# A change to a kernel

A Trainium2 kernel in raw Bass. Each change is traced through the code before it is run; then its result is given, and at the end why.

## The inputs

From the reference program:

~~~python
D_MODEL = 1024
BATCH = 1
SEQ = 256
DEPTH = 2
N_MIXERS = 2
N_LAYERS_A = (DEPTH + 1) // 2
N_LAYERS_B = DEPTH // 2
A_HEADS = 4
A_QK_DIM = D_MODEL // (2 * A_HEADS)
A_V_DIM = D_MODEL // A_HEADS
A_CHUNK = 128
A_HQ = A_HEADS * A_QK_DIM
A_HV = A_HEADS * A_V_DIM
A_IN_COLS = 2 * A_HQ + 2 * A_HV + 2 * A_HEADS
B_HEADS = 8
B_HEAD_DIM = D_MODEL // (2 * B_HEADS)
B_V_DIM = 2 * B_HEAD_DIM
B_ROT_DIM = B_HEAD_DIM // 4
ROPE_THETA = 500000.0
Q_BLOCK = 128
B_IN_COLS = 3 * D_MODEL
N_EXPERTS = 16
N_GROUPS = 4
EXPERTS_PER_GROUP = N_EXPERTS // N_GROUPS
TOP_K = 2
D_EXPERT = 512
MOE_BLOCK = 128
EPS = 1e-6
RW_HEADS = 8
RW_HEAD = 64
RW_DIM = RW_HEADS * RW_HEAD
RW_LORA_W = 64
RW_LORA_A = 64
RW_LORA_G = 128
RW_SPLITS = [RW_DIM, 2 * RW_DIM, 3 * RW_DIM, 3 * RW_DIM + RW_LORA_W,
             3 * RW_DIM + RW_LORA_W + RW_LORA_A]
SG_GROUPS = 4
SG_CHUNK = 128
SG_GROUP_DIM = 128
SG_DIM = SG_GROUPS * SG_GROUP_DIM
AB_IN_DIM = AB_SHIFT_DIM + 2 * SG_DIM
MLA_HEADS = 16
def setup_inputs(seed=0):
    out = dict(first_inputs(seed))
    for name, value in second_inputs(seed + 1).items():
        if name != "x":
            out[name + "_2"] = value
    return out
def setup_inputs(seed=0):
    import zlib
    import numpy as np
    out = dict(_drawn_inputs(seed))
    spreads = {}
    factors = {'a_h_norm': 3.146,
     'b_q_norm': 5.425,
     'b_k_norm': 7.773,
     'b_lam_k1': 2.699,
     'b_lam_k2': 3.351,
     'b_o_norm': 3.678,
     'rw_w2_2': 8.0,
     'rw_a0_2': 2.877,
     'rw_k_k_2': 8.0,
     'rw_k_a_2': 4.887,
     'rw_gn_g_2': 8.0,
     'rw_gn_b_2': 7.707,
     'sg_ln_g_2': 8.0,
     'sg_ln_b_2': 8.0,
     'sg_b_2': 2.749,
     'mla_q_norm_2': 8.0,
     'mla_kv_norm_2': 8.0,
     'moe_b_group_2': 8.0,
     'moe_b_expert_2': 8.0}
    for name, (base, spread) in spreads.items():
        noise = np.random.default_rng([zlib.crc32(name.encode()), seed]).standard_normal(out[name].shape)
        drawn = base * np.exp(spread * noise) if base else spread * noise
        out[name] = jnp.asarray(drawn.astype(out[name].dtype))
    for name, factor in factors.items():
        out[name] = (out[name] * factor).astype(out[name].dtype)
    return out
~~~

## The kernel

This version passes the check below. Parts that the changes do not touch are left out, as marked.

~~~python
from contextlib import ExitStack, contextmanager
import math
import numpy as np
import concourse.bass as bass
from concourse import mybir
F32 = mybir.dt.float32
I32 = mybir.dt.int32
ALU = mybir.AluOpType
ACT = mybir.ActivationFunctionType
AX_X = mybir.AxisListType.X
P = 128
D = 1024
KT = D // P
S = 256
TT = S // P
RING = 6
SLOT = 4096
BUF = 2048
# ... lines 19 to 28 left out
EPS_COL, LN_EPS_COL, GN_EPS_COL, ONE_COL, WARM_COL = 26, 27, 28, 29, 30
CAP = 64
NARROW = 32
FIXED = 2
MAXLEFT = 14
def shape_constants():
# ... lines 35 to 76 left out
    names, at, parts = {}, 0, []
# ... lines 78 to 81 left out
    return names, np.ascontiguousarray(np.concatenate(parts, axis=1))
# ... lines 83 to 109 left out
def stage(nc, tag, names):
    names = names.split()
    first = STAGE_SEM0 if STAGE_SEMS[0] != STAGE_SEM0 else STAGE_SEM_END - len(names)
    STAGE_SEMS[0] = first
    with ExitStack() as held:
        sems = [held.enter_context(nc.semaphore(f"{tag}_{n}", num=first + i)) for i, n in enumerate(names)]
        with nc.Block() as block:
            yield (block, *sems)
        nc.gpsimd.sem_clear(range(first, first + len(names)))
# ... lines 119 to 139 left out
class Chip:
    def __init__(self, nc, t, ctx, cnames):
        self.nc, self.t = nc, t
        def sb(name, shape, dt=F32):
            return ctx.enter_context(nc.sbuf_tensor(name, shape, dt))
        self.ring = sb("ring", [P, RING, SLOT])
        self.X = sb("X", [P, KT, S])
        self.H = sb("H", [P, KT, S])
        self.big = sb("scratch", [P, NBUF * BUF])
        self.B = [self.big[:, i * BUF:(i + 1) * BUF] for i in range(NBUF)]
        self.PS = ctx.enter_context(nc.psum_tensor("PS", [P, 8, BANK], F32))
        self.vec = sb("vec", [P, NVEC])
        self.mod = sb("mod", [P, 96])
        self.small = sb("small", [P, 64])
        self.route = sb("route", [P, 136 + S])
        self.later_in = ctx.enter_context(nc.semaphore("later_in"))
        self.later = 0
        self.left = sb("left", [1, 64], I32)
        self.act_rows = sb("act_rows", [P, 512])
        self.late = sb("late", [P, BUF])
        self.ada_win = self.late[:, 0:KT * 63].rearrange("p (k n) -> p k n", k=KT)
        self.ada_ones = sb("ada_ones", [P, 63])
        self.ident = sb("ident", [P, P])
        self.ones = sb("ones", [P, P])
        self.ones64 = sb("ones64", [P, P])
        self.consts = t["consts"]
        self.cnames = cnames
        self.slot_loaded = [ctx.enter_context(nc.semaphore(f"slot_loaded{i}")) for i in range(RING)]
        self.slot_free = [ctx.enter_context(nc.semaphore(f"slot_free{i}")) for i in range(RING)]
        self.plan = []
        self.used = 0
        self.spare_loaded = [ctx.enter_context(nc.semaphore(f"spare_loaded{i}")) for i in range(3)]
# ... lines 172 to 177 stand in the diff
    def v(self, name, j=0, w=1):
        at, _ = VCOL[name]
        return self.vec[:, at + j:at + j + w]
    def const(self, name):
        at, w = self.cnames[name]
        return self.consts[:, at:at + w]
    def row(self, name, j=0, w=None):
        at, ww = RCOL[name]
        w = ww if w is None else w
        return self.t["rows"][0:1, at + j:at + j + w].to_broadcast([P, w])
    def unit(self, u):
        _, a, b = self.plan[u].shape
        return self.ring[:, u % RING, 0:a * b].rearrange("p (a b) -> p a b", b=b)
    def loaded(self, eng, u):
        eng.wait_ge(self.slot_loaded[u % RING], 16 * (u // RING + 1))
    def freed(self, u):
        return self.slot_free[u % RING]
    def load(self, sp, v):
        if v >= len(self.plan) or v in self.dynamic:
            return
        if v >= RING:
            sp.wait_ge(self.slot_free[v % RING], v // RING)
        sp.dma_start(self.unit(v), self.plan[v]).then_inc(self.slot_loaded[v % RING], 16)
    def spare(self, i):
        x, at = self.spare_plan[self.spare_used][i]
# ... lines 203 to 208 left out
    def catch_up(self, sp, most=RING):
        for v in self.pending[:most]:
            self.load(sp, v)
        self.pending = self.pending[most:]
# ... lines 213 to 215 left out
def w_units(w, widths=None):
    k, n = w.shape
    v = w.rearrange("(k p) n -> p k n", p=P)
    out, at = [], 0
    widths = widths or [min(SLOT // (k // P), n)] * (n // min(SLOT // (k // P), n))
    for b in widths:
        out.append(v[:, :, at:at + b])
        at += b
    assert at == n
    return out
def project(C, tag, tiles, units, evict, on="act", nb=4, loads=(), late={}, late_evict=None,
# ... lines 227 to 233 left out
    with stage(nc, tag, "chain summed evicted late_evicted aside reply landed") as (
# ... lines 235 to 247 left out
        def gone(eng, i):
            if i in late:
                eng.wait_ge(late_evicted, sum(j in late for j in range(i + 1)))
            else:
                eng.wait_ge(evicted, sum(j not in late for j in range(i + 1)))
        @block.tensor
        def _(pe):
            seen = -1
            for i, (u, pairs, M, N) in enumerate(tiles):
                if i in tensor_at:
                    tensor_at[i](pe, aside, reply)
                if u is not None and u > seen:
                    C.loaded(pe, u0 + u)
                    seen = u
                if i >= nb:
                    gone(pe, i - nb)
                if late.get(i) is not None:
                    gone(pe, late[i]) if late[i] >= 0 else pe.wait_ge(aside, -late[i])
# ... lines 266 to 311 left out
def cm_tiles(C, u, x, cols=None, m=P, kt=KT, at=0):
    w = C.unit(C.used + u)
    cols = cols or w.shape[2] - at
    return [(u, [(w[:, k, at + j * m:at + (j + 1) * m], x[:, k, :]) for k in range(kt)], m, S)
            for j in range(cols // m)]
def tm_tiles(C, u, x, kt=KT, cols=slice(None)):
    w = C.unit(C.used + u)
    return [(u, [(x[:, k, tt * P:(tt + 1) * P], w[:, k, cols]) for k in range(kt)], P, w[:, 0, cols].free_size())
            for tt in range(TT)]
def norm(C, tag, src, groups, per, mat, n, eps, sq, out, post=None, affine=None, center=None, floor=None,
# ... lines 322 to 327 left out
    banks = groups // gb
# ... lines 329 to 447 left out
class Router:
    def __init__(self, outputs, groups, scores=None):
        self.outputs, self.groups, self.scores = outputs, groups, scores
# ... lines 451 to 458 left out
def modulated_norm(C, tag, gain, shift, scale, loads=(), before=None, ahead=(), router=None):
# ... lines 460 to 467 left out
def layer_norm(C, tag, src, g, b, loads=(), before=None, ahead=(), router=None, fill=None, fill_mid=None):
# ... lines 469 to 471 left out
def ada_unit(C, pe, at, u, last_u=23):
# ... lines 473 to 484 left out
        last = C.nc.vector.tensor_scalar(acc, w[:, k, :], c, None, ALU.mult) if k == 0 else \
# ... lines 486 to 491 left out
        last = C.nc.tensor.matmul(C.PS[:, bank, at + j:at + j + 1], fold[:, j * P:(j + 1) * P], C.ones[:, 0:1],
                                  start=True, stop=True)
# ... lines 494 to 498 left out
def begin(C):
    nc, t = C.nc, C.t
    rows = C.B[8][:, 512:1024]
    gain, shift, scale = C.v("norm1", 0, 8), C.mod[:, 0:8], C.mod[:, 8:16]
# ... lines 503 to 506 left out
    with stage(nc, "begin", names) as (block, chain, small_in, x_in, cleared, silu, windowed, squared, square_sum, logged,
# ... lines 508 to 524 left out
        def _(act):
# ... lines 526 to 533 left out
            nc.scalar.activation(r, C.PS[:, 0, 0:S], ACT.Ln, scale=1.0 / D, bias=C.small[:, EPS_COL:EPS_COL + 1]).then_inc(logged, 1)
            act.wait_ge(logged, 1)
            nc.scalar.activation(r, r, ACT.Exp, scale=-0.5).then_inc(root, 1)
            act.wait_ge(summed, 1)
            nc.scalar.copy(rows, C.PS[:, ADA_BANK, :]).then_inc(taken, 1)
# ... lines 539 to 542 left out
        def _(pe):
# ... lines 544 to 553 left out
            pe.wait_ge(taken, 1)
# ... lines 555 to 558 left out
        def _(dve):
# ... lines 560 to 570 left out
            for k in range(KT):
                nc.vector.scalar_tensor_tensor(C.H[:, k, :], C.X[:, k, :], gain[:, k:k + 1], r, ALU.mult, ALU.mult).then_inc(scaled, 1)
# ... lines 573 to 579 left out
            dve.sem_inc(modulated, 1)
            for k in range(1, KT, 2):
                nc.vector.tensor_scalar(C.H[:, k, :], C.H[:, k, :], a[:, k:k + 1], shift[:, k:k + 1], ALU.mult, ALU.add)
    C.used += FIRST
def add_residual(C, gate):
    def evict(dve, i, ps):
        return C.nc.vector.scalar_tensor_tensor(C.X[:, i, :], ps, gate[:, i:i + 1], C.X[:, i, :], ALU.mult, ALU.add)
    return evict
def add_alpha(C, dst):
# ... lines 589 to 601 stand in the diff
        while self.at < upto:
            t, k = divmod(self.at, KT)
            u, pairs, _ = self.tiles[t]
# ... lines 605 to 612 stand in the diff
            self.at += 1
    def made_in(self, slot):
        return len(self.tiles) * slot // self.slots
    def take(self, dve, made, taken, upto):
        while self.seen < upto:
            t = self.seen
            dve.wait_ge(made, t + 1)
            u, _, dst = self.tiles[t]
            if u != self.kept and (t + 1 == len(self.tiles) or self.tiles[t + 1][0] != u):
# ... lines 622 to 628 stand in the diff
    W = maps * 2 * P
    E = [buf[:, i * W:(i + 1) * W].rearrange("p (m k) -> p m k", m=maps) for i in range(4)]
    at = 4 * W
    PT = [buf[:, at + i * 2 * P:at + (i + 1) * 2 * P].rearrange("p (b q) -> p b q", b=2) for i in range(2)]
    at += 4 * P
    mx = [buf[:, at + 2 * i:at + 2 * i + maps] for i in range(4)]
# ... lines 635 to 654 stand in the diff
                    h, qb = items[i]
                    if i >= ahead:
                        pe.wait_ge(expd, i - ahead + 1)
                    for m in range(maps):
                        pairs = scores(h, m, qb, nks[i])
                        for k, (lhsT, rhs) in enumerate(pairs):
                            last = nc.tensor.matmul(C.PS[:, first[i % ahead] + m, 0:nks[i] * P], lhsT, rhs,
                                                    start=(k == 0), stop=(k == len(pairs) - 1))
                    last.then_inc(scored, 1)
                between(i)
                if 3 <= i < n + 3:
                    j = i - 3
                    pe.wait_ge(probs, j + 1)
                    if j >= 2:
                        pe.wait_ge(probs_T, j - 1)
                    for b in range(nks[j]):
                        last = nc.tensor.transpose(C.PS[:, 2 + j % 2, b * P:(b + 1) * P],
                                                   E[j % 4][:, 0, b * P:(b + 1) * P], C.ident[:, :])
                    last.then_inc(transposed, 1)
                between(i)
                if i >= 4:
# ... lines 676 to 687 stand in the diff
        @block.vector
        def _(dve):
            mark, need = marker(dve, chain)
            for i in range(n + 2):
                j = i - 2
                if i < n:
                    nk = nks[i]
                    dve.wait_ge(scored, i + 1)
# ... lines 696 to 698 left out
                if j >= 0:
                    e, s = E[j % 4], sm[j % 4]
                    w = nks[j] * P
                    dve.wait_ge(expd, j + 1)
                    inverse = mark(nc.vector.reciprocal(s, s))
                if i < n:
                    if causal:
                        need(masked)
                    if i >= 4:
                        dve.wait_ge(expd, i - 3)
                    top = mark(nc.vector.tensor_reduce(mx[i % 4], bank(i, 0, nk * P), AX_X, ALU.max))
                if j >= 0:
                    need(inverse)
                    if maps == 2:
                        second = mark(nc.vector.tensor_scalar(e[:, 1, 0:w], e[:, 1, 0:w], s[:, 1:2], lam, ALU.mult, ALU.mult))
                    else:
                        nc.vector.tensor_scalar(e[:, 0, 0:w], e[:, 0, 0:w], s[:, 0:1], None, ALU.mult).then_inc(probs, 1)
                if i < n:
                    need(top)
                    nc.vector.tensor_scalar(mx[i % 4], mx[i % 4], -scale, None, ALU.mult).then_inc(limit, 1)
                if j >= 0 and maps == 2:
                    need(second)
# ... lines 721 to 727 stand in the diff
            for i in range(n + 4):
                if 3 <= i < n + 3:
                    j = i - 3
                    act.wait_ge(transposed, j + 1)
                    if j >= 2:
                        act.wait_ge(pv_done, j - 1)
                    nc.scalar.copy(PT[j % 2][:, 0:nks[j], :],
                                   C.PS[:, 2 + j % 2, 0:nks[j] * P].rearrange("p (b q) -> p b q", q=P)).then_inc(probs_T, 1)
                if i >= 4:
                    j = i - 4
                    h, qb = items[j]
# ... lines 739 to 745 stand in the diff
                    if i >= 4:
                        act.wait_ge(transposed, i - 3)
                    for m in range(maps):
                        last = nc.scalar.activation(E[i % 4][:, m, 0:nks[i] * P], C.PS[:, first[i % ahead] + m, 0:nks[i] * P],
                                                    ACT.Exp, bias=mx[i % 4][:, m:m + 1], scale=scale,
                                                    accum_out=sm[i % 4][:, m:m + 1])
                    last.then_inc(expd, 1)
class MemoryValues:
    BANKS = (2, 3)
    def __init__(self, C, units, mem):
        self.C, self.units, self.mem = C, units, mem
        self.at = 0
    def keep(self):
        return self.C.ring[:, self.mem % RING, KT * S:].rearrange("p (t v) -> p t v", t=TT)
    def fill(self, pe, n):
        C, M = self.C, self.C.unit(self.mem)
        for self.at in range(self.at, self.at + n):
            t, k = divmod(self.at, KT)
            a, tt = divmod(t, TT)
            if self.at == 0:
                C.loaded(pe, self.mem)
            if k == 0 and tt == 0:
                C.loaded(pe, self.units[a])
            last = C.nc.tensor.matmul(C.PS[:, self.BANKS[tt], :], M[:, k, tt * P:(tt + 1) * P], C.unit(self.units[a])[:, k, :],
                                      start=(k == 0), stop=(k == KT - 1))
            if k == KT - 1:
                last.then_inc(C.values_made, 1)
        self.at += 1
    def take(self, act, t):
        C = self.C
        a, tt = divmod(t, TT)
        act.wait_ge(C.values_made, t + 1)
        C.nc.scalar.copy(self.keep()[:, tt, a * 512:(a + 1) * 512], C.PS[:, self.BANKS[tt], :])
        if tt == TT - 1:
            act.sem_inc(C.freed(self.units[a]), 1)
def tiles3(x, j0=0, n=KT):
    return x[:, j0 * S:(j0 + n) * S].rearrange("p (j t) -> p j t", t=S)
# ... lines 783 to 789 left out
DA_UNITS = "wawawawaww"
DA_OUT_UNITS = "wawaaa"
def mlstm(C):
    nc = C.nc
    Q, K_ = tiles3(C.B[0], 0, 4), tiles3(C.B[0], 4, 4)
    V = C.B[1].rearrange("p (t v) -> p t v", t=TT)
    O = tiles3(C.B[2])
# ... lines 797 to 804 left out
    at = [i for i, x in enumerate(ML_UNITS) if x == "w"]
    tiles = cm_tiles(C, at[0], C.H) + cm_tiles(C, at[1], C.H) + tm_tiles(C, at[2], C.H) + tm_tiles(C, at[3], C.H) \
# ... lines 807 to 822 left out
    def fold(dve, link, evicted, aside, reply, landed):
        for n, at in enumerate(fold_at):
            link(ada_fold(C, dve, link, at, FOLD[n]))
            dve.sem_inc(C.freed(at), 1)
            dve.sem_inc(aside, 1)
# ... lines 828 to 837 left out
    with stage(nc, "ml_gate", "chain abs_z log1p u_ready u_T rows_taken rows_T") as (
            block, chain, abs_z, log1p, u_ready, u_T, rows_taken, rows_T):
        @block.vector
        def _(dve):
# ... lines 842 to 846 left out
            dve.sem_inc(abs_z, 1)
# ... lines 848 to 891 left out
    with stage(nc, "ml_mix", names) as (block, chain, bcast, scored, lowered, expd, weighted, summed, abs_den, divided, gated,
                                        squared, square_sum, logged, root):
        @block.tensor
        def _(pe):
            def scores(h):
# ... lines 897 to 992 left out
    at = [i for i, x in enumerate(order) if x == "w"]
# ... lines 994 to 1016 left out
def diff_attention(C):
    nc = C.nc
    Q, K_ = tiles3(C.B[0]), tiles3(C.B[1])
    V = C.B[2].rearrange("p (t v) -> p t v", t=TT)
    O = tiles3(C.B[3])
    m = C.B[9]
    rot, mask, inv = m[:, 0:P], m[:, P:2 * P], m[:, 256:257]
# ... lines 1024 to 1026 left out
    lam = C.small[:, 16:24]
    at = [i for i, x in enumerate(DA_UNITS) if x == "w"]
    tiles = sum([cm_tiles(C, u, C.H) for u in at[0:4]], []) + tm_tiles(C, at[4], C.H) + tm_tiles(C, at[5], C.H)
# ... lines 1030 to 1036 left out
        a, tt = divmod(i - 16, 2)
# ... lines 1038 to 1042 left out
    def tables(dve, link, aside):
# ... lines 1044 to 1056 left out
        dve.sem_inc(aside, 1)
# ... lines 1058 to 1060 left out
    def sines(act, aside):
# ... lines 1062 to 1065 left out
        nc.scalar.activation(lam[:, 2:4], lam[:, 0:2], ACT.Exp).then_inc(aside, 1)
    R8 = tiles3(C.B[6])
# ... lines 1068 to 1073 left out
    with ExitStack() as held:
        squared, square_sum, logged, root, normed, scaled, turned, roped, folded, added_up = (
            held.enter_context(nc.semaphore(f"da_{n}")) for n in (
# ... lines 1077 to 1079 left out
        def log(act, c):
            act.wait_ge(square_sum, c + 1)
            nc.scalar.activation(chunks[c][3], two(4 + c % 2), ACT.Ln, bias=C.small[:, EPS_COL:EPS_COL + 1],
                                 scale=1.0 / 64).then_inc(logged, 1)
        def inverse_roots(act, cs):
            for c in cs:
                act.wait_ge(logged, c + 1)
                nc.scalar.activation(chunks[c][3], chunks[c][3], ACT.Exp, scale=-0.5).then_inc(root, 1)
# ... lines 1088 to 1118 left out
        def vector_part(dve, link, evicted, aside, reply, landed):
            dve.wait_ge(landed, 16 * len(diff_attention_loads(C)))
            tables(dve, link, aside)
            for n in range(4):
                link(ada_fold(C, dve, link, fold_at[n], HELD[n]))
                dve.sem_inc(C.freed(fold_at[n]), 1)
                dve.sem_inc(folded, 1)
            for cs in (range(4), range(4, 8)):
# ... lines 1127 to 1134 left out
                    nc.vector.tensor_tensor(r, x, wide(cos), ALU.mult).then_inc(scaled, 1)
                for c in cs:
                    x, _, tmp, r = chunks[c]
                    dve.wait_ge(turned, c + 1)
                    link(nc.vector.tensor_tensor(tmp, two(6 + c % 2), wide(sin), ALU.mult))
                    dve.wait_ge(scaled, c + 1)
# ... lines 1141 to 1154 stand in the diff
    def __init__(self, C):
        self.C, self.unit, self.at = C, C.used, 0
        self.mem, self.keys = tiles3(C.late), C.H[:, :, :]
    def product(self, k, j):
        return self.C.unit(self.unit)[:, k, j * P:(j + 1) * P], self.mem[:, k, :]
    def fill(self, pe, n):
        C = self.C
        if self.at == 0:
            C.loaded(pe, self.unit)
        for self.at in range(self.at, self.at + n):
# ... lines 1165 to 1169 left out
    def take(self, eng, copy, j):
        eng.wait_ge(self.C.keys_made, j + 1)
        copy(self.keys[:, j, :], self.C.PS[:, self.BANKS[j], 0:S])
# ... lines 1173 to 1176 left out
def mla(C, early):
# ... lines 1178 to 1181 left out
    V = C.B[4].rearrange("p (t v) -> p t v", t=TT)
    CQ, CKV = tiles3(C.B[5], 0, 2), tiles3(C.B[5], 2, 2)
    kpe = C.B[5][:, 4 * S:5 * S]
    R = tiles3(C.B[5], 5, 2)
    O = tiles3(C.B[6])
    m = C.B[9]
    mask = m[:, P:2 * P]
    cos, sin = m[:, 256:512], m[:, 512:768]
    WQ = C.big[:, 6 * BUF:8 * BUF].rearrange("p (k h c) -> p k h c", k=2, c=P)
    WK = C.B[8][:, 0:1024].rearrange("p (k c) -> p k c", c=P)
    T = C.B[8][:, 1024:2048].rearrange("p (n h t) -> p n h t", n=2, h=2)
# ... lines 1193 to 1195 left out
    tiles = cm_tiles(C, 0, C.X) + [(None, [(WK[:, k, :], C.X[:, k, :]) for k in range(KT)], P, S)]
# ... lines 1197 to 1201 left out
    def weights(dve, link, evicted, aside, reply, landed):
# ... lines 1203 to 1206 left out
        dve.sem_inc(C.freed(u0 + 1), 1)
# ... lines 1208 to 1210 left out
        dve.sem_inc(C.freed(u0 + 2), 1)
# ... lines 1212 to 1218 left out
    def post(link, b):
# ... lines 1220 to 1223 left out
    norm(C, "mla_n", both, 2, 2, C.ones[:, :], 256, EPS_COL, SQ, R, post,
         fill=(lambda pe: early.fill(pe, 8), lambda act: early.take(act, nc.scalar.copy, 2)))
    wkv = C.unit(C.used + 1)
    tiles = [(None, [(WQ[:, k, h, :], CQ[:, k, :]) for k in range(2)], P, S) for h in range(16)]
# ... lines 1228 to 1239 left out
        g, tt = divmod(i - 24, 2)
# ... lines 1241 to 1255 left out
    XK, XV, mem = early.keys, C.B[5].rearrange("p (t v) -> p t v", t=TT), early.mem
    k1, v0 = k0 + 5, k0 + 6
    fill = [(k0, [early.product(k, 3) for k in range(KT)], XK[:, 3, :])]
# ... lines 1259 to 1261 left out
    attention(C, "mla_att", [(h, qb) for h in range(16) for qb in range(TT)], 96 ** -0.5, True, 1,
              lambda h, mm, qb, nk: [(QS[h // 8][0:96, h % 8, qb * P:(qb + 1) * P], KS[h // 8][0:96, h % 8, 0:nk * P])],
              lambda h, kb: [(V[:, kb, h * 64:(h + 1) * 64], 64, 0)],
              (lambda h, qb: O[64 * (h % 2):64 * (h % 2) + 64, h // 2:h // 2 + 1, qb * P:(qb + 1) * P], None),
              C.B[7], mask, fill, (v0, v0 + RING), k1)
    C.used += 2
    T = tiles3(C.B[0])
    project(C, "mla_out", cm_tiles(C, 0, O) + cm_tiles(C, 1, O), 2, add_alpha(C, T), on="dve")
    return T
def cross_attention(C, tag, src, gain, bias, begun=None):
    nc = C.nc
# ... lines 1273 to 1289 stand in the diff
        return nc.scalar.copy(Q[:, i - first_q, :] if i >= first_q else place[i], ps)
    cen, sq, r = tiles3(C.B[6]), tiles3(C.B[7]), C.B[9][:, 0:S]
    means, squares = C.PS[:, 4, 0:S], C.PS[:, 5, 0:S]
    with ExitStack() as held:
        mean_sum, centered, squared, square_sum, logged, root, scaled, normed = (
            held.enter_context(nc.semaphore(f"{tag}_ln_{n}")) for n in (
# ... lines 1296 to 1320 left out
        def act_root(act, aside, evicted):
            act.wait_ge(square_sum, 1)
            nc.scalar.activation(r, squares, ACT.Ln, bias=C.small[:, LN_EPS_COL:LN_EPS_COL + 1], scale=1.0 / D).then_inc(logged, 1)
            act.wait_ge(logged, 1)
            nc.scalar.activation(r, r, ACT.Exp, scale=-0.5).then_inc(root, 1)
# ... lines 1326 to 1329 left out
        def pe_wait(pe, aside, reply):
            pe.wait_ge(normed, KT)
        if made:
            at = dict(tensor_at={0: pe_means, 2: pe_squares, first_q: pe_wait}, scalar_at={0: act_squares, 2: act_root, 3: act_bias})
        else:
# ... lines 1335 to 1341 stand in the diff
    at = {}
    if not made:
        C.pending = list(range(begun.mem + RING, C.used + RING))
        at = dict(vector_at={0: lambda dve, link, aside, reply: dve.sem_inc(C.freed(begun.mem), 1)})
    project(C, tag + "out", cm_tiles(C, 0, O) + cm_tiles(C, 1, O), 2, add_alpha(C, T), on="dve", **at)
    return T
class Moe:
    def __init__(self, C, E):
        self.E, self.cap = E, CAP
        self.wide = 4 if E == 16 else 3
        self.first_wide = E == 16
        self.htok = C.B[6].rearrange("p (t d) -> p t d", t=TT)
        self.yacc = tiles3(C.B[7])
        b = C.big[:, 8 * BUF:10 * BUF]
        self.xg = b[:, 0:1024].rearrange("p (k c) -> p k c", k=KT)
        self.yg = b[:, 1024:2048]
        self.gT = b[:, 2048:2048 + S]
        self.gT_next = b[:, 3840:3840 + S]
        self.pick = b[:, 2304:2560].rearrange("p (t c) -> p t c", t=TT)
        self.sil = b[:, 2560:3072]
        self.actT = b[:, 3072:3584].rearrange("p (f c) -> p f c", f=4)
        self.actT_narrow = b[:, 3072:3328].rearrange("p (f c) -> p f c", f=4)
        self.pick_w = b[:, 3584:3840].rearrange("p (t c) -> p t c", t=TT)
        self.act = C.act_rows[:, :]
        w = E + 2
        self.rank = C.route[:, 0:2 * w].rearrange("p (t e) -> p t e", t=TT)
        self.gate = C.route[:, 2 * w:4 * w].rearrange("p (t e) -> p t e", t=TT)
        self.iota = C.route[:, 136:136 + S]
        self.left = C.left[0:1, 0:32]
        self.order = C.left[0:1, 32:32 + E - FIXED]
        self.list_row = C.H[:, :, :].rearrange("p k t -> p (k t)")[0:1, :]
        self.count = self.list_row[:, 544:544 + E]
        self.slots = self.list_row[:, 760:760 + E]
        self.ow_gu = C.big[:, 0:8192]
        self.ow_down = C.big[:, 8192:12288].rearrange("p (k n) -> p k n", k=4)
class Leftover:
    def __init__(self, C, M):
        h = C.H[:, :, :].rearrange("p k t -> p (k t)")
        self.htok = M.htok
        self.pick = h[:, 0:128].rearrange("p (t c) -> p t c", t=TT)
        self.pick_w = h[:, 128:384].rearrange("p (t c) -> p t c", t=TT)
        self.gT_next = h[:, 384:640]
        self.xg = h[:, 640:1152].rearrange("p (k c) -> p k c", k=KT)
# ... lines 1385 to 1405 left out
def route(C, tag, M, X, hier, ahead, sources):
    nc = C.nc
    E, G = M.E, 4
# ... lines 1409 to 1415 left out
    def take(n, w=None):
        at = o[0]
        o[0] += TT * n
        return b[:, at:at + TT * n].rearrange("p (t n) -> p t n", t=TT)
# ... lines 1420 to 1432 left out
    place, more, hits, rank_of, number = table(64, n), table(96, E), table(128, n), table(160, 1), table(161, 1)
    with stage(nc, tag, "chain logits sig chosen ranks ex tokens picked weighed gathered ranked placed ordered") as (
            block, chain, logits, sig, chosen, ranks, ex, tokens, picked, weighed, gathered, ranked, placed, ordered):
        @block.sync
        def _(sp):
# ... lines 1438 to 1441 left out
            for j in range(EARLY):
                v = u0 + 3 + j
                sp.wait_ge(C.slot_free[v % RING], v // RING)
# ... lines 1445 to 1604 left out
    live, before, key, one, first = (o1(i) for i in range(5))
# ... lines 1606 to 1619 left out
        place = M.iota[0:1, part * m + 1:part * m + m + 1].unsqueeze(2).to_broadcast([1, m, n])
# ... lines 1621 to 1627 left out
    for tt in range(TT):
# ... lines 1629 to 1640 left out
def gather(C, M, w, done, rows=None):
# ... lines 1642 to 1644 left out
        for tt in range(TT):
            nc.tensor.matmul(C.PS[:, k // 4, (k % 4) * P:(k % 4) * P + w], M.htok[:, tt, k * P:(k + 1) * P],
                             M.pick[:, tt, 0:w], start=(tt == 0), stop=(tt == 1))
    for tt in range(TT):
        last = nc.tensor.transpose(C.PS[0:rows, 3, tt * P:(tt + 1) * P], M.pick_w[:, tt, 0:rows], C.ident[:, :])
    last.then_inc(done, 1)
def take_gathered(C, M, w, done, rows=None):
# ... lines 1652 to 1656 left out
def row_product(C, x, ws, bank, col=slice(None), ks=None):
# ... lines 1658 to 1668 left out
        for tt in range(TT):
            nc.tensor.matmul(C.PS[:, 0, 64 * k:64 * k + 64], M.htok[:, tt, k * P:(k + 1) * P], M.pick[:, tt, 0:64],
                             start=(tt == 0), stop=(tt == 1))
    for tt in range(TT):
        last = nc.tensor.transpose(C.PS[:, 1, tt * P:(tt + 1) * P], M.pick_w[:, tt, :], C.ident[:, :])
# ... lines 1674 to 1720 left out
        last = nc.tensor.transpose(C.PS[:, bank, f * P:f * P + w], M.act[0:w, f * P:(f + 1) * P], C.ident[0:w, 0:w])
# ... lines 1722 to 1726 left out
        last = nc.tensor.matmul(C.PS[:, bank, j * S:(j + 1) * S], M.yg[0:w, d * P:(d + 1) * P], gT[0:w, :],
                                start=True, stop=True)
# ... lines 1729 to 1733 left out
def experts(C, tag, M, sources, halves, left, left_gate, left_up):
# ... lines 1735 to 1744 left out
    with stage(nc, tag, names) as (block, picked, gathered, taken, first_done, gate_done, up_done, silu_done, act_ready, act_turned,
# ... lines 1746 to 1977 left out
        def _(dve):
# ... lines 1979 to 2013 left out
            def left_over(n):
                e, first = entry(dve, 1, n, E - 1), entry(dve, 1 + MAXLEFT, n, S - 64)
                for tt in range(TT):
                    col = bass.ds(e, 1)
# ... lines 2018 to 2047 left out
    M = Moe(C, 16)
# ... lines 2049 to 2059 left out
def moe2(C, tag, l):
    t = C.t
    M = Moe(C, 32)
# ... lines 2063 to 2068 left out
    T = M.yacc
# ... lines 2070 to 2082 left out
def mixer_ab(C, close):
    nc = C.nc
    B = C.B
# ... lines 2086 to 2099 left out
    tiles = cm_tiles(C, 0, C.X) + tm_tiles(C, 1, C.X) + cm_tiles(C, 2, C.X)
# ... lines 2101 to 2103 left out
    late = {i: -3 for i in range(first_mix, len(tiles))}
# ... lines 2105 to 2150 left out
    def mixed(link, i, ps):
        g, tt = divmod(i - first_mix, 2)
        c = slice(tt * P, (tt + 1) * P)
        link(nc.vector.tensor_tensor(q3[:, i - first_mix, :], ps, bs[:, g, :], ALU.add))
        return nc.vector.tensor_tensor(MIX[:, 4 + g, c], q3[:, i - first_mix, :], U[:, g, c], ALU.mult)
# ... lines 2156 to 2177 left out
    to_end = PC.unsqueeze(3).to_broadcast([P, 4, S // RC, RC])
    Btok, Ktok = (B[4][:, i * 1024:(i + 1) * 1024].rearrange("p (t c) -> p t c", t=TT) for i in range(2))
    Htok, Vtok = (B[2][:, i * 1024:(i + 1) * 1024].rearrange("p (t c) -> p t c", t=TT) for i in range(2))
    SQ = At
    banks = lambda at: C.PS[:, at:at + 2, :].rearrange("p b (h t) -> p (b h) t", t=S)
# ... lines 2183 to 2189 stand in the diff
        @block.tensor
        def _(pe):
            def low_rank(j0, lhsT, rhs):
                for j in range(4):
                    if j0 + j >= 4:
# ... lines 2195 to 2219 left out
            pe.wait_ge(made, 1)
# ... lines 2221 to 2223 left out
            pe.wait_ge(made, 2)
# ... lines 2225 to 2227 left out
        def _(act):
# ... lines 2229 to 2239 left out
            nc.scalar.activation(RN, RN, ACT.Exp, scale=-0.5).then_inc(root, 1)
            nc.scalar.activation(Bt, CS, ACT.Exp, scale=-1.0).then_inc(expd, 1)
# ... lines 2242 to 2245 left out
            nc.scalar.activation(Rt, CS, ACT.Exp).then_inc(expd, 1)
            nc.scalar.activation(At, LW, ACT.Exp).then_inc(expd, 1)
            act.wait_ge(expd, 3)
# ... lines 2249 to 2256 left out
        def _(dve):
# ... lines 2258 to 2278 left out
            dve.sem_inc(unit_k, 1)
            link(nc.vector.tensor_tensor(BV, KK, A, ALU.mult))
            dve.wait_ge(expd, 1)
            link(nc.vector.tensor_tensor(Kt, K2, Bt, ALU.mult))
            link(nc.vector.tensor_tensor(Bt, BV, Bt, ALU.mult))
            dve.wait_ge(expd, 2)
            link(nc.vector.tensor_copy(PC, by_chunk(Rt)[:, :, :, RC - 1]))
            nc.vector.tensor_tensor(by_chunk(Bs), by_chunk(Bt), to_end, ALU.mult).then_inc(made, 1)
            nc.vector.tensor_tensor(by_chunk(Ks), by_chunk(Kt), to_end, ALU.mult).then_inc(made, 1)
            nc.vector.tensor_tensor(Rt, r, Rt, ALU.mult)
            dve.wait_ge(expd, 3)
# ... lines 2290 to 2463 left out
    unit = Hf[:, 0:64]
# ... lines 2465 to 2467 left out
    with stage(nc, "rw_seq", names) as (block, chain, united, diagonal, added_u, made_m, u_taken, m_taken, extra, r_ready, stepped,
# ... lines 2469 to 2544 left out
        def _(pool):
            nc.gpsimd.tensor_tensor(unit, C.ident[:, 0:64], C.ident[:, 64:128], ALU.add).then_inc(united, 1)
# ... lines 2547 to 2576 left out
    def post(link, b):
# ... lines 2578 to 2583 left out
    norm(C, "rw_gn", YT, 4, 1, C.ones64[:, :], 64, GN_EPS_COL, B[7][:, 0:1024], RN, post, center=YI, setup=setup,
         fill=(lambda pe: values.fill(pe, 8), lambda act: values.take(act, 2)))
    T = tiles3(B[0])
    project(C, "ab_out", cm_tiles(C, 0, MIX) + cm_tiles(C, 1, MIX), 2, add_alpha(C, T), on="dve")
    return T, values
def weight_plan(t):
    plan, spare, dynamic = [], [], set()
    def experts_of(parts, n, buffers):
        units = [w for e in range(0, n, 2) for x in parts for w in (x[e], x[e + 1])]
        spare.append(list(zip(units[3:6], buffers)))
        dynamic.update(range(len(plan) + 3, len(plan) + len(units) - 3))
        return units[0:3] + units[6:]
    def mixed(order, w):
        return [next(w if x == "w" else ada) for x in order]
    ada = iter(w_units(t["w_ada"][0]) + w_units(t["w_ada"][1]))
    plan += [next(ada) for _ in range(FIRST)]
    for l in range(2):
# ... lines 2601 to 2607 stand in the diff
        if l == 0:
# ... lines 2609 to 2615 stand in the diff
            plan += xa[0:1] + w_units(w[:, 0:512]) + [w.rearrange("(k p) n -> p k n", p=P)[:, :, 448:544]]
            plan += w_units(t["mla_wq_b_2"]) + w_units(t["mla_wkv_b_2"])
            plan += xa[1:3] + w_units(t["mla_w_out_2"]) + xa[3:4]
        plan += w_units(t["xa_wq_2"][l]) + w_units(t["xa_wo_2"][l])
        plan += experts_of(moe2_rows(t, l), 32, (2, 0, 1))
    return plan, spare, dynamic
def two_blocks(nc, t, cnames, out):
    with ExitStack() as ctx:
        C = Chip(nc, t, ctx, cnames)
        C.plan, C.spare_plan, C.dynamic = weight_plan(t)
# ... lines 2626 to 2634 left out
        for l in range(2):
            gb = lambda n: (C.v(f"ln{n}_g_2", 8 * l, 8), C.v(f"ln{n}_b_2", 8 * l, 8))
            T, begun = (mla(C, early), None) if l else mixer_ab(C, close)
            T = cross_attention(C, f"xa{l}", T, *gb(1), begun)
            memory = [] if l else [(tiles3(C.late), t["mem_T"])]
# ... lines 2640 to 2643 left out
            else:
                early = EarlyKeys(C)
# ... lines 2646 to 2655 left out
def lay_out(x):
    parts = []
# ... lines 2658 to 2705 left out
~~~

## The check

Each version is built for the chip and then run in the instruction-level simulator with its race detector on. The run must end, and the outputs must be finite and agree with the reference within bounds. A version can fail by a data race, a semaphore race, a deadlock, NaN or inf, wrong values, a read of memory that it has not written, or a refusal by the build. The simulator fills memory that was never written with NaN and refuses most reads of bytes that still belong to an earlier tile.

## Change 1, to the kernel above

~~~diff
--- before.py
+++ after.py
@@ -172,6 +172,7 @@
         self.spare_plan = []
         self.dynamic = set()
         self.values_made = ctx.enter_context(nc.semaphore("values_made"))
+        self.early_made = ctx.enter_context(nc.semaphore("early_made"))
         self.keys_made = ctx.enter_context(nc.semaphore("keys_made"))
         self.pending = []
         self.spare_used = 0
@@ -589,13 +590,12 @@
     def evict(dve, i, ps):
         return C.nc.vector.scalar_tensor_tensor(dst[:, i, :], C.X[:, i, :], ALPHA, ps, ALU.mult, ALU.add)
     return evict
-FILL_BANKS = (6, 7)
 class Filler:
-    def __init__(self, C, tiles, slots, kept):
-        self.C, self.tiles, self.slots, self.kept = C, tiles, slots, kept
+    def __init__(self, C, tiles, slots, kept, banks):
+        self.C, self.tiles, self.slots, self.kept, self.banks = C, tiles, slots, kept, banks
         self.at = self.slot = self.seen = 0
     def place(self, t):
-        return self.C.PS[:, FILL_BANKS[t % 2], 0:S]
+        return self.C.PS[:, self.banks[t % len(self.banks)], 0:S]
     def fill(self, pe, made, taken):
         self.slot += 1
         upto = KT * len(self.tiles) * self.slot // self.slots
@@ -605,8 +605,8 @@
             if k == 0:
                 if t == 0 or u != self.tiles[t - 1][0]:
                     self.C.loaded(pe, u)
-                if t >= 2:
-                    pe.wait_ge(taken, t - 1)
+                if t >= len(self.banks):
+                    pe.wait_ge(taken, t - len(self.banks) + 1)
             last = self.C.nc.tensor.matmul(self.place(t), *pairs[k], start=(k == 0), stop=(k == KT - 1))
             if k == KT - 1:
                 last.then_inc(made, 1)
@@ -622,7 +622,7 @@
                 dve.sem_inc(self.C.freed(u), 1)
             self.C.nc.vector.tensor_copy(dst, self.place(t)).then_inc(taken, 1)
             self.seen += 1
-def attention(C, tag, items, scale, causal, maps, scores, values, combine, buf, mask, fill=(), fill_loads=(), kept=None):
+def attention(C, tag, items, scale, causal, maps, scores, values, combine, buf, mask, fill=(), fill_loads=(), kept=None, fill_from=0, memory=None):
     nc = C.nc
     dest, lam = combine
     n = len(items)
@@ -635,20 +635,25 @@
     sm = [buf[:, at + 8 + 2 * i:at + 8 + 2 * i + maps] for i in range(4)]
     nks = [(qb + 1 if causal else TT) for _, qb in items]
     first = ((0, 1) if fill else (0, 1, 6, 7), (0, 6))[maps - 1]
+    values_in, fill_in = ((4, 5), (6, 7)) if maps == 1 else ((4,), (5,))
     ahead = len(first)
     bank = lambda i, w0, w1: C.PS[:, first[i % ahead]:first[i % ahead] + maps, w0:w1]
-    filler = Filler(C, fill, 3 * n, kept)
-    with stage(nc, tag, "chain scored limit expd probs transposed probs_T pv_done out fill_made fill_taken") as (
-            block, chain, scored, limit, expd, probs, transposed, probs_T, pv_done, out, fill_made, fill_taken):
+    filler = Filler(C, fill, 3 * (n - fill_from), kept, fill_in)
+    with stage(nc, tag, "chain scored limit expd probs transposed probs_T pv_done out fill_made fill_taken memory_in") as (
+            block, chain, scored, limit, expd, probs, transposed, probs_T, pv_done, out, fill_made, fill_taken, memory_in):
         if fill:
             @block.sync
             def _(sp):
+                if memory is not None:
+                    sp.dma_start(memory, C.t["mem_T"]).then_inc(memory_in, 16)
                 for v in fill_loads:
                     C.load(sp, v)
         @block.tensor
         def _(pe):
             def between(i):
-                if fill and i < n:
+                if fill and fill_from <= i < n:
+                    if memory is not None and filler.at == 0:
+                        pe.wait_ge(memory_in, 16)
                     filler.fill(pe, fill_made, fill_taken)
             for i in range(n + 4):
                 if i < n:
@@ -676,12 +681,12 @@
                     j = i - 4
                     h, qb = items[j]
                     pe.wait_ge(probs_T, j + 1)
-                    if j >= 2:
-                        pe.wait_ge(out, j - 1)
+                    if j >= len(values_in):
+                        pe.wait_ge(out, j - len(values_in) + 1)
                     for x in range(len(values(h, 0))):
                         for b in range(nks[j]):
                             vv, M, col = values(h, b)[x]
-                            last = nc.tensor.matmul(C.PS[0:M, 4 + j % 2, col * P:(col + 1) * P], vv,
+                            last = nc.tensor.matmul(C.PS[0:M, values_in[j % len(values_in)], col * P:(col + 1) * P], vv,
                                                     PT[j % 2][:, b, :], start=(b == 0), stop=(b == nks[j] - 1))
                     last.then_inc(pv_done, 1)
                 between(i)
@@ -721,7 +726,7 @@
                     nc.vector.scalar_tensor_tensor(e[:, 0, 0:w], e[:, 0, 0:w], s[:, 0:1], e[:, 1, 0:w],
                                                    ALU.mult, ALU.subtract).then_inc(probs, 1)
                 if fill and i < n:
-                    filler.take(dve, fill_made, fill_taken, filler.made_in(3 * (i - 1)))
+                    filler.take(dve, fill_made, fill_taken, filler.made_in(3 * max(0, i - 1 - fill_from)))
             filler.take(dve, fill_made, fill_taken, len(fill))
         @block.scalar
         def _(act):
@@ -739,7 +744,7 @@
                     act.wait_ge(pv_done, j + 1)
                     _, M, _ = values(h, 0)[0]
                     parts = len(values(h, 0))
-                    nc.scalar.copy(dest(h, qb), C.PS[0:M, 4 + j % 2, 0:parts * P].rearrange(
+                    nc.scalar.copy(dest(h, qb), C.PS[0:M, values_in[j % len(values_in)], 0:parts * P].rearrange(
                         "p (b q) -> p b q", b=parts)).then_inc(out, 1)
                 if i < n:
                     act.wait_ge(limit, i + 1)
@@ -1141,14 +1146,28 @@
                     nc.vector.tensor_tensor(x, r, tmp, ALU.add).then_inc(roped, 1)
         project(C, "da_in", tiles, len(DA_UNITS), evict, nb=3, loads=diff_attention_loads(C), vector=vector_part, scalar_at={i: scalar_part(i) for i in range(2, 18)},
                 tensor_at={i: tensor_part(i) for i in range(3, 20)})
+    x0, mem, early = C.used, C.H[:, :, :], tiles3(C.late, 0, 4)
+    product = lambda k, j: (C.unit(x0)[:, k, j * P:(j + 1) * P], mem[:, k, :])
+    fill = [(x0, [product(k, j) for k in range(KT)], early[:, j, :]) for j in range(3)]
     attention(C, "da_att", [(h, qb) for h in range(8) for qb in range(TT)], 64 ** -0.5, True, 2,
               lambda h, mm, qb, nk: [(Q[64 * mm:64 * mm + 64, h, qb * P:(qb + 1) * P], K_[64 * mm:64 * mm + 64, h, 0:nk * P])],
               lambda h, kb: [(V[:, kb, h * P:(h + 1) * P], P, 0)],
-              (lambda h, qb: O[:, h:h + 1, qb * P:(qb + 1) * P], lam[:, 4:5]), C.big[:, 5 * BUF:7 * BUF], mask)
+              (lambda h, qb: O[:, h:h + 1, qb * P:(qb + 1) * P], lam[:, 4:5]), C.big[:, 5 * BUF:7 * BUF], mask,
+              fill, kept=x0, fill_from=3, memory=mem)
+    C.pending = [x0 + RING]
+    def last_key(pe):
+        for k in range(KT):
+            last = nc.tensor.matmul(C.PS[:, 6, 0:S], *product(k, 3), start=(k == 0), stop=(k == KT - 1))
+        last.then_inc(C.early_made, 1)
+    def take_key(act):
+        act.wait_ge(C.early_made, 1)
+        act.sem_inc(C.freed(x0), 1)
+        nc.scalar.copy(early[:, 3, :], C.PS[:, 6, 0:S])
     def post(link, b):
         o = O[:, 2 * b:2 * b + 2, :]
         nc.vector.scalar_tensor_tensor(o, o, C.small[:, 24:25], R8[:, 2 * b:2 * b + 2, :], ALU.mult, ALU.mult)
-    norm(C, "da_on", O, 8, 1, C.ones[:, :], P, EPS_COL, C.B[4], R8, post)
+    norm(C, "da_on", O, 8, 1, C.ones[:, :], P, EPS_COL, C.B[4], R8, post, fill=(last_key, take_key))
+    C.used += 1
     out_with_folds(C, "da_out", DA_OUT_UNITS, O, C.mod[:, 64:72], 20, C.B[0])
 class EarlyKeys:
     BANKS = (5, 6, 5)
@@ -1273,17 +1292,18 @@
     Q, O = tiles3(C.B[1]), tiles3(C.B[4])
     made = begun is None
     if made:
-        M, K_, V = tiles3(C.late), C.H[:, :, :], C.B[5].rearrange("p (t v) -> p t v", t=TT)
+        M, K_, V = tiles3(C.late), [C.H[:, j, :] for j in range(KT)], C.B[5].rearrange("p (t v) -> p t v", t=TT)
         units = 3
         tiles = cm_tiles(C, -4, M)[2:4] + tm_tiles(C, 0, M)
-        place = [K_[:, 6 + j, :] for j in range(2)] + [V[:, tt, 512:1024] for tt in range(TT)]
+        place = K_[6:8] + [V[:, tt, 512:1024] for tt in range(TT)]
         refills = [C.used + 2] + list(range(C.used + RING, C.used + RING + units))
     else:
-        M, K_, V = C.unit(begun.mem), tiles3(C.B[2]), begun.keep()
-        units = 7
-        tiles = tm_tiles(C, 1, M)[1:] + cm_tiles(C, 2, M) + cm_tiles(C, 4, M)
-        place = [V[:, 1, 512:1024]] + [K_[:, j, :] for j in range(KT)]
-        refills = range(C.used + RING, C.used + RING + 3)
+        M, V = C.unit(begun.mem), begun.keep()
+        K_ = [tiles3(b, 0, 4)[:, j, :] for b in (C.late, C.B[2]) for j in range(4)]
+        units = 6
+        tiles = tm_tiles(C, 1, M)[1:] + cm_tiles(C, 3, M)
+        place = [V[:, 1, 512:1024]] + K_[4:8]
+        refills = range(C.used + RING, C.used + RING + 2)
     first_q = len(tiles)
     tiles += cm_tiles(C, units - 2, C.X) + cm_tiles(C, units - 1, C.X)
     def evict(act, i, ps):
@@ -1335,7 +1355,7 @@
             at = dict(tensor_at={1: pe_means, 3: pe_squares, first_q: pe_wait}, scalar_at={1: act_squares, 3: act_root, 5: act_bias})
         project(C, tag + "in", tiles, units, evict, vector=dve_norm, refills=refills, **at)
     attention(C, tag + "att", [(h, qb) for h in range(4) for qb in range(TT)], 256 ** -0.5, False, 1,
-              lambda h, mm, qb, nk: [(Q[:, 2 * h + k, qb * P:(qb + 1) * P], K_[:, 2 * h + k, :]) for k in range(2)],
+              lambda h, mm, qb, nk: [(Q[:, 2 * h + k, qb * P:(qb + 1) * P], K_[2 * h + k]) for k in range(2)],
               lambda h, kb: [(V[:, kb, h * 256 + x * P:h * 256 + (x + 1) * P], P, x) for x in range(2)],
               (lambda h, qb: O[:, 2 * h:2 * h + 2, qb * P:(qb + 1) * P], None), C.B[6], None)
     T = tiles3(C.B[0])
@@ -2183,7 +2203,7 @@
     bank_sums, bank_bonus = banks(4), banks(0)
     bank_rank = lambda j: C.PS[:, (0, 1, 6, 7)[j], 0:S]
     turned_at = (6, 6, 4)
-    values = MemoryValues(C, (C.used + 2, C.used + 3), C.used + 5)
+    values = MemoryValues(C, (C.used + 2, C.used + 3), C.used + 4)
     names = "chain scaled_k squared square_sum floored logged root unit_k summed evicted bonus_in bonus expd made turned v_taken"
     with stage(nc, "rw_prep", names) as (block, chain, scaled_k, squared, square_sum, floored, logged, root, unit_k, summed, evicted,
                                          bonus_in, bonus, expd, made, turned, v_taken):
@@ -2601,7 +2621,7 @@
         if l == 0:
             plan += mixed(ML_UNITS, iter(w_units(t["a_w_in"][:, 0:3072]))) + mixed(ML_OUT_UNITS, iter(w_units(t["a_w_out"])))
         else:
-            plan += mixed(DA_UNITS, iter(w_units(t["b_w_in"]))) + mixed(DA_OUT_UNITS, iter(w_units(t["b_w_out"])))
+            plan += mixed(DA_UNITS, iter(w_units(t["b_w_in"]))) + w_units(t["xa_wkv_2"][0])[0:1] + mixed(DA_OUT_UNITS, iter(w_units(t["b_w_out"])))
         gu, dn = moe1_rows(t, l)
         plan += experts_of((gu[:, :, 0:4, :], gu[:, :, 4:8, :], dn), 16, (1, 2, 0))
     for l in range(2):
@@ -2609,7 +2629,7 @@
             w = w_units(t["ab_w_in_2"], [512, 512, 512, 256, 512, 512])
             xa = w_units(t["xa_wkv_2"][0])
             plan += w[4:6] + w[3:4] + w[0:3] + w_units(t["ab_w_out_2"])
-            plan += xa[2:4] + xa[0:1] + [t["mem_T"]] + xa[1:2]
+            plan += xa[2:4] + [t["mem_T"]] + xa[1:2]
         else:
             w = t["mla_w_in_2"]
             xa = w_units(t["xa_wkv_2"][1])
~~~

### Trace

1. Inventory.
   - Chip: one new semaphore, `early_made`.
   - `Filler`: takes a `banks` tuple; its PE reuse wait becomes `taken >= t - len(banks) + 1`.
   - `attention`: adds `fill_from`, `memory` and stage semaphore `memory_in`. The banks become `values_in, fill_in = ((4, 5), (6, 7)) if maps == 1 else ((4,), (5,))`. The slot count is `3 * (n - fill_from)` and the DVE drain point is `3 * max(0, i - 1 - fill_from)`.
   - `diff_attention`: fills three key tiles from `C.H` into `C.late`, makes a fourth in norm `da_on` through bank 6, sets `C.pending`, and adds 1 to `C.used`.
   - `cross_attention`: `K_` becomes a list over `C.late` and `B[2]`, with 6 units and two refills.
   - `rw_prep` and `weight_plan`: `mem` moves from +5 to +4; one `xa_wkv_2` unit moves into layer B's plan.

2. PSUM banks in `da_att`. With maps = 2, `first` is (0, 6), so scores use banks 0, 1, 6 and 7. Transposes use 2 and 3, value products use 4, and the filler uses 5. Do two roles share a bank? No, the eight banks are disjoint by role. For mla, maps = 1 with a fill gives scores 0 and 1, transposes 2 and 3, values 4 and 5, and fill 6 and 7, as before.

3. Single value bank 4. PE iteration i writes item j = i-4 and waits `out >= j` for j >= 1. At i = 5 it needs out >= 1. ACT gives that in its iteration 4, after `transposed >= 2` (PE iteration 4) and `pv_done >= 1` (PE iteration 4). At i = 10 it needs out >= 6, from ACT iteration 9, which waits for `pv_done >= 6` from PE iteration 9. At i = 19, out >= 15 comes from ACT iteration 18. Every dependency points to an earlier PE iteration, so the bank is reused in order and this wait makes no cycle.

4. Memory DMA. `sp.dma_start(memory, C.t["mem_T"]).then_inc(memory_in, 16)` writes H. PE runs `pe.wait_ge(memory_in, 16)` while `filler.at == 0`, before the first fill product. The Trainium skill's DMA page says that the full 16 means all data has landed, so PE reads landed bytes. The earlier reader of H, project `da_in`, sits in a preceding stage.

5. Filler schedule on PE. There are n = 8 * 2 = 16 items, `fill_from` is 3, and slots = 3 * 13 = 39. Three tiles of KT = 8 products make 24 steps. `between(i)` is called three times per iteration: after scores, after transposes and after value products. Iteration i therefore runs slots 3(i-3)+1 to 3(i-3)+3.
   - i = 3: slots 1 to 3, upto = 24*3//39 = 1.
   - i = 6: slots 10 to 12, upto = 288//39 = 7.
   - i = 7: slot 13 gives 312//39 = 8, so step 7 ends tile 0 and raises `made` to 1. Slot 14 gives 336//39 = 8, nothing new. Slot 15 gives 360//39 = 9, so step 8 runs: t = 1, k = 0.

6. The wait at step 8. With `banks = (5,)`, `if t >= len(self.banks): pe.wait_ge(taken, t - len(self.banks) + 1)` becomes `taken >= 1`. PE waits here at the last `between` of iteration 7, before the scores of item 8. Which DVE iteration raises `taken` to 1?

7. Drain schedule on DVE. The call is `filler.take(..., filler.made_in(3 * max(0, i - 1 - fill_from)))` at the end of iteration i, and `made_in(slot)` is `3 * slot // 39`.
   - i = 3 and 4: argument 0, result 0.
   - i = 7: argument 9, 27//39 = 0.
   - i = 8: argument 12, 36//39 = 0.
   - i = 9: argument 15, 45//39 = 1.
   
   So the copy of tile 0 with `.then_inc(taken, 1)` is in DVE iteration 9. The final `take(..., len(fill))` stands after the loop, later still.

8. Can DVE reach the end of iteration 9 while PE sits in iteration 7? DVE iteration 8 contains `dve.wait_ge(scored, i + 1)`, which is scored >= 9. Each PE score iteration adds one at `last.then_inc(scored, 1)`, so after PE iteration 7 the count is 8. The ninth increment is in PE iteration 8, behind the blocked wait. PE waits for `taken >= 1`, DVE waits for `scored >= 9`, and each increment stands behind the other wait in program order. ACT raises neither semaphore. This is a cycle.

9. Could another increment release it? `taken` is `fill_taken`, raised only in `Filler.take`, and only DVE calls that. TensorE's ability to pull LDWEIGHTS ahead does not help: the skill's tensor page says that matmuls stay in program order, and those of item 8 come after the waiting one. The old form with two banks did not wait until t = 2, asking only `taken >= 1`. With this schedule, t = 2 starts at step 16, upto 17 at slot 28, i = 12, long after DVE iteration 9. The single bank is what closes the cycle. The order is fixed by Python-unrolled numbers, so timing cannot change it.

10. Mla's filler for comparison: two banks, `fill_from` 0, so its slots and drain points equal the old ones (a negative argument at i = 0 is now 0, taking nothing either way). No change there.

11. Remaining places. `early = tiles3(C.late, 0, 4)` covers `late[:, 0:1024]`, over `ada_win` at columns 0 to 503. `out_with_folds` runs afterwards, and the lines of `ada_fold` that choose the scalar `c` are left out, so whether the windows are still needed stays open. This write comes first in DVE iteration 9, after the hang.
    The fourth key goes to bank 6 in `da_on`; the norm's banks are left out. In `cross_attention`, the tiles are 1 value tile plus 4 keys, and `place` has 1 + 4 entries, so first_q = 5 matches. The units in order are wkv2, wkv3, mem, wkv1, wq twice; `values` uses used+2, used+3 and mem used+4 after the two output units, which agrees with the plan.

12. Weighing. Nothing before item 8 of `da_att` shows a printed fault. The cycle between `fill_taken` and `scored` is certain on every schedule and is met in layer B of the first block, ahead of the open `ada_win` and bank 6 questions. The forecast is that the run stops with PE on `fill_taken >= 1` and DVE on `scored >= 9`.

Verdict before the run: it deadlocks (chance of passing: 3 in 100).

### Result

The version deadlocked.

~~~text
DeadlockException: Deadlock detected!
simulate(): machine quiescent with 19 timeline(s) still parked — deadlock:
  Core 0: DVE waits for PE, PE waits for DVE.
  The program has branches, so an instruction said to be still to come may never run.
  Core 0: DVE is stuck at I-4574 (TensorTensor, kernel.py:703): da_att_scored (Sem201) is 8 and must be >= 9. PE I-4364 (Matmult, kernel.py:666) would add 1, but comes 2 instructions after I-4361, where PE is stuck; 7 more instructions would add to it.
  Core 0: PE is stuck at I-4361 (Matmult, kernel.py:610): da_att_fill_taken (Sem210) is 0 and must be >= 1. DVE I-4600 (TensorCopy, kernel.py:623) would add 1, but comes 14 instructions after I-4574, where DVE is stuck; 2 more instructions would add to it.
  Core 0: SP is stuck at I-4846 (EventSemaphore, just before kernel.py:201): barrier_Pool_Activation_PE_DVE_SP_release (Sem97) is 0 and must be >= 1. PL I-4849 (EventSemaphore, just before kernel.py:118) would add 4, but
~~~

## Trying a fix

Steps 6 to 8 found this fault: the message's `da_att_fill_taken` 0, needing 1, is step 6's PE wait, and `da_att_scored` 8, needing 9, is step 8's DVE wait. The drain point must let DVE iteration 7 take tile 0, which slot 13 has already made.

~~~diff
--- before.py
+++ after.py
@@ -727,5 +727,5 @@
                                                    ALU.mult, ALU.subtract).then_inc(probs, 1)
                 if fill and i < n:
-                    filler.take(dve, fill_made, fill_taken, filler.made_in(3 * max(0, i - 1 - fill_from)))
+                    filler.take(dve, fill_made, fill_taken, filler.made_in(3 * max(0, i + 1 - fill_from)))
             filler.take(dve, fill_made, fill_taken, len(fill))
         @block.scalar
~~~

DVE iteration 7 now has 45//39 = 1 and iteration 11 has 81//39 = 2, each before the score wait that could block it. PE iteration i needs ordinary DVE results only through iteration i-1, so the earlier drain adds no reverse cycle, in mla either. The `ada_win` overlap in `C.late` and the norm's use of bank 6 rest on left-out lines and may still show as wrong values or races. Chance of passing: 66 in 100.

The patched version passed the check.

The run confirms that taking tile 0 in DVE iteration 7 and tile 1 in iteration 11 ends the deadlock; it was not run on a chip. Both are needed: the old drain point reached 81//39 = 2 only in DVE iteration 13, behind `scored >= 14`, while PE asks for `taken >= 2` at slot 28, in iteration 12, before it issues the scores of item 13. The patch cures the cycle and keeps the single bank and the three fills. It gives up the slack between fill and copy: DVE may now wait for a tile that PE finishes in the same iteration. Mla, which already passed, drains two items earlier too. No other printed place needs the change.

## Why change 1 failed

The deciding rule is that a consumer's release must not stand behind a wait whose increment the producer issues only after waiting for that release. It follows from the printed program order of both engines. Before the change `da_att` had no filler, and mla's two banks put the first reuse wait off to the third tile, so the late drain was harmless. A chip would hang too: the skill's hang guide lists unsatisfiable semaphore waits, and its tensor page keeps matmuls in program order.

The trace in hindsight. The forecast was right. Steps 5 to 8 decided it, and the recount agrees with them. Step 9 also holds: with two banks the first wait falls at slot 28, in PE iteration 12, which DVE iteration 9 precedes. The doubts of step 11, on `ada_win` and on the banks of norm `da_on`, rested on left-out lines, and the deadlock came before either could show. The patched version leaves both uses as they are, and it passed the simulator check; that says nothing about a chip.

To carry over. When a change cuts the banks that a filler rotates through, or moves its fills or its drains, work out for each release the producer iteration that waits for it and the consumer iteration that gives it. Check that the consumer does not first need something the producer issues after that wait.
